# A change to a kernel

A Trainium2 kernel in raw Bass. Each change is traced through the code before it is run; then its result is given, and at the end why.

## The inputs

From the reference program:

~~~python
D_MODEL = 1024
BATCH = 1
SEQ = 512
DEPTH = 2
GRID_W = 64
CTX_LEN = 256
N_MIXERS = 3
RW_HEAD = 64
RW_HEADS = D_MODEL // RW_HEAD
RW_DECAY_LORA = 64
RW_AAA_LORA = 64
RW_GATE_LORA = 128
AT_HEAD = 128
AT_Q_HEADS = D_MODEL // AT_HEAD
AT_KV_HEADS = 2
Q_BLOCK = 128
ROPE_BASE = 10000.0
NA_HEAD = 64
NA_HEADS = D_MODEL // NA_HEAD
WIN_H = 8
WIN_W = 16
D_FF = -(-8 * D_MODEL // (3 * 256)) * 256
N_RWKV = len(range(0, DEPTH, N_MIXERS))
N_GQA = len(range(1, DEPTH, N_MIXERS))
N_NA = len(range(2, DEPTH, N_MIXERS))
RMS_EPS = 1e-6
LNX_EPS = 64e-5
NORM_EPS = 1e-12
kernel_name = "hybrid_rwkv7_gqa_natten_prefix_dit"
~~~

The reference program's inputs, by name, type and shape:

~~~text
x: float32 [1, 512, 1024]
c: float32 [1, 1024]
ctx: float32 [1, 256, 1024]
c_ctx: float32 [1024]
mod_w: float32 [2, 1024, 6144]
mod_b: float32 [2, 6144]
norm_mix: float32 [2, 1024]
norm_ffn: float32 [2, 1024]
ff_w1: float32 [2, 1024, 2816]
ff_w3: float32 [2, 1024, 2816]
ff_w2: float32 [2, 2816, 1024]
rw_mu: float32 [1, 6, 1024]
rw_wr: float32 [1, 1024, 1024]
rw_wk: float32 [1, 1024, 1024]
rw_wv: float32 [1, 1024, 1024]
rw_wo: float32 [1, 1024, 1024]
rw_w0: float32 [1, 2, 1024]
rw_w1: float32 [1, 2, 1024, 64]
rw_w2: float32 [1, 2, 64, 1024]
rw_a0: float32 [1, 2, 1024]
rw_a1: float32 [1, 2, 1024, 64]
rw_a2: float32 [1, 2, 64, 1024]
rw_g1: float32 [1, 1024, 128]
rw_g2: float32 [1, 128, 1024]
rw_kk: float32 [1, 1024]
rw_ka: float32 [1, 1024]
rw_rk: float32 [1, 16, 64]
rw_lnx_g: float32 [1, 1024]
rw_lnx_b: float32 [1, 1024]
at_wq: float32 [1, 1024, 1024]
at_wk: float32 [1, 1024, 256]
at_wv: float32 [1, 1024, 256]
at_wo: float32 [1, 1024, 1024]
at_gq: float32 [1, 128]
at_gk: float32 [1, 128]
na_wqkv: float32 [0, 1024, 3072]
na_wo: float32 [0, 1024, 1024]
na_gq: float32 [0, 64]
na_gk: float32 [0, 64]
na_rpb: float32 [0, 16, 15, 31]
~~~

## The kernel

This version passes the check below. Parts that the changes do not touch are left out, as marked.

~~~python
from contextlib import ExitStack
import numpy as np
import concourse.bass as bass
from concourse import mybir
F32 = mybir.dt.float32
F32R = mybir.dt.float32r
ALU = mybir.AluOpType
ACT = mybir.ActivationFunctionType
AX = mybir.AxisListType.X
P = 128
D = 1024
CT = D // P
# ... lines 13 to 16 left out
PAD = TOK + 1
# ... lines 18 to 50 left out
def signal(eng, ins, sem, value):
    ins.then_inc(sem, 1)
    eng.wait_ge(sem, value)
def need(eng, sem, n):
    if not isinstance(n, int) or n > 0:
        eng.wait_ge(sem, n)
# ... lines 57 to 76 left out
class Modulation:
    def __init__(self, c, ctx, d, name, deep, batches):
        sb = lambda n, s: ctx.enter_context(c.nc.sbuf_tensor(f"{name}_{n}", s, F32))
        sem = lambda n: ctx.enter_context(c.nc.semaphore(f"{name}_{n}"))
# ... lines 81 to 95 left out
    def load(self, sp, n, i):
        piece = 2 * (n - self.first) + i
        need(sp, self.product, piece - self.deep + 1)
# ... lines 99 to 101 left out
    def multiply(self, pe, n):
        batch = self.batch_of(n)
        slot = n - self.batches[batch][0]
        if slot == 0:
            need(pe, self.stored, batch - 1)
# ... lines 107 to 122 left out
    def copy(self, act, batch):
        act.wait_ge(self.product, 2 * (sum(self.batches[batch]) - self.first))
        need(act, self.turned, batch)
# ... lines 126 to 139 left out
def opening(c, d, a, spilled):
    nc = c.nc
    T = TOK // P
    with ExitStack() as ctx:
        sb = lambda n, s: ctx.enter_context(nc.sbuf_tensor(n, s, F32))
        sem = lambda n: ctx.enter_context(nc.semaphore(n))
# ... lines 146 to 175 left out
        with nc.Block() as block:
# ... lines 177 to 193 left out
            def _(pe):
# ... lines 195 to 203 left out
                def turn_raw(k):
                    need(pe, raw_copied, 2 * (k - 1))
                    turn_x(xt, k, raw_bank(k), turned)
                def turn_scaled(k):
                    need(pe, a_lat, k - 2)
                    need(pe, a_ctx, k - 2)
# ... lines 210 to 300 left out
class Norm:
    LATENT, CONTEXT = 4, 5
    def __init__(self, c, h, layer, kind, hi, lo, segs):
        self.c, self.nc, self.h, self.layer, self.kind, self.hi, self.lo, self.segs = c, c.nc, h, layer, kind, hi, lo, segs
# ... lines 305 to 366 left out
    def high(self, act, k):
        for q, (at, n) in enumerate(self.segs):
            act.wait_ge(self.normed, self.steps + len(self.segs) * k + q + 1)
            act.activation(self.hi[:, k, at:at + n], self.x[:, k % 3, at:at + n], ACT.Identity, bias=self.shift(k, at))\
                .then_inc(self.rounded, 1)
    def low(self, dve, k):
        for q, (at, n) in enumerate(self.segs):
            dve.wait_ge(self.rounded, self.steps + len(self.segs) * k + q + 1)
            dve.scalar_tensor_tensor(self.lo[:, k, at:at + n], self.x[:, k % 3, at:at + n], self.shift(k, at),
                                     self.hi[:, k, at:at + n].bitcast(F32), ALU.add, ALU.subtract).then_inc(self.rest, 1)
    def ready(self, pe, k):
        pe.wait_ge(self.rest, self.steps + len(self.segs) * (k + 1))
class SplitWeights:
    def __init__(self, c, ctx, name, k_tiles, units, loads, raw=None):
        sb = lambda n, dt: [ctx.enter_context(c.nc.sbuf_tensor(f"{name}_{n}{s}", [P, k_tiles, P], dt)) for s in range(2)]
        self.nc = c.nc
        self.raw, self.hi, self.lo = raw or sb("raw", F32), sb("hi", F32R), sb("lo", F32R)
        self.loaded, (self.rounded, self.rest, self.product) = c.weight_sems[0:2], c.weight_sems[2:5]
        self.at, self.loads = c.weight_units, c.weight_loads
        c.weight_units, c.weight_loads = c.weight_units + units, [c.weight_loads[s] + loads[s] for s in range(2)]
    def free(self, sp, n):
        need(sp, self.rest, self.at + n - 1)
    def load(self, sp, n, s, src):
        self.free(sp, n)
        sp.dma_start(self.raw[s][:, 0:src.shape[1], :], src).then_inc(self.loaded[s], 16)
    def round(self, act, n, s, pairs_before, k_tiles):
        act.wait_ge(self.loaded[s], 16 * (self.loads[s] + pairs_before + 1))
        need(act, self.product, self.at + n - 1)
        signal(act, self.nc.scalar.copy(self.hi[s][:, 0:k_tiles, :], self.raw[s][:, 0:k_tiles, :]), self.rounded,
               self.at + n + 1)
    def subtract(self, eng, n, s, k_tiles):
        eng.wait_ge(self.rounded, self.at + n + 1)
        signal(eng, eng.tensor_tensor(self.lo[s][:, 0:k_tiles, :], self.raw[s][:, 0:k_tiles, :],
                                                 self.hi[s][:, 0:k_tiles, :].bitcast(F32), ALU.subtract), self.rest,
               self.at + n + 1)
def blocks_of(segs):
    return ((0, HALF_TOK), (HALF_TOK, HALF_TOK)) if len(segs) == 2 else segs
def pieces_of(segs):
    if len(segs) == 2:
        return ((0, 0, 0, CTX, 1), (0, CTX, CTX, HALF_TOK - CTX, 0), (1, 0, HALF_TOK, HALF_TOK, 0))
    return ((0, 0, CTX, LAT, 0),)
def three_passes(pe, out, w, x, first, last, onto=False):
    for n, (a, b) in enumerate(((w[0], x[0]), (w[0], x[1]), (w[1], x[0]))):
        mm = pe.matmul(out, a, b, start=(first and n == 0), stop=(last and n == 2), skip_group_check=onto)
    return mm
def rwkv_inputs(c, d, a, xx, hidden, full, dram):
    nc = c.nc
    with ExitStack() as ctx:
        sb = lambda n, s, dt=F32: ctx.enter_context(nc.sbuf_tensor(n, s, dt))
        sem = lambda n: ctx.enter_context(nc.semaphore(n))
        w = SplitWeights(c, ctx, "proj", CT, 3 * (CT + 1), (15, 14))
        batches = [(n, min(MOD_SHARE, MOD_BLOCKS - n)) for n in range(MOD_EARLY, MOD_BLOCKS, MOD_SHARE)]
        mods = Modulation(c, ctx, d, "mod1", 3, batches)
        gains = sem("norm_gains")
        mix_hi = [sb(f"mix_hi{s}", [P, CT, PAD], F32R) for s in range(2)]
        mix_lo = [sb(f"mix_lo{s}", [P, CT, PAD], F32R) for s in range(2)]
        out = [sb(f"proj_out{s}", [P, TOK]) for s in range(2)]
        shifted, mixed, mix_rounded, mix_rest = (sem(n) for n in ("shifted", "mixed", "mix_rounded", "mix_rest"))
        factored, kept_part = sem("mix_factors"), sem("own_part")
        small_copied = sem("hidden_copied")
        evac_lat, evac_ctx, kept = sem("proj_lat_copied"), sem("proj_ctx_copied"), sem("rkv_stored")
        small = (d["rw_w1"][0].rearrange("e (k p) r -> p k e r", p=P),
                 d["rw_a1"][0].rearrange("e (k p) r -> p k e r", p=P),
                 d["rw_g1"][0].rearrange("(k p) r -> p k r", p=P))
        large = [d[n][0].rearrange("(k p) e -> p k e", p=P) for n in ("rw_wr", "rw_wk", "rw_wv")]
        MU = (0, 1, 2, 4, 3, 5)
        UNITS = 3 * (CT + 1)
        AHEAD = 6
        def mods_after(u):
            counts = [4 if n % (CT + 1) == CT else 1 for n in range(UNITS - 1)] + [0]
            first = MOD_EARLY + AHEAD + sum(counts[:u])
            return list(range(first, min(first + counts[u], MOD_BLOCKS)))
        class Unit:
            def __init__(self, first, i=0):
                if isinstance(i, int):
                    first, i = first + 2 * i, 0
                self.i, self.n, self.s = i, first + 2 * i, first % 2
                self.loads = first // 2 + i + (1 if first >= (CT, 2 * CT + 1)[self.s] else 0)
                self.first = first
            def plus(self, n):
                return Unit(self.first + n, self.i)
        def schedule(E):
            E.factors()
            for k in range(2):
                E.keep(k)
            for k in range(CT):
                E.mix(0, k, k % 2)
                if k + 2 < CT:
                    E.keep(k + 2)
                if k == 1:
                    E.split(Unit(0))
                if k < AHEAD:
                    E.mod_load(MOD_EARLY + k)
            between = {k + 1: MOD_EARLY + k for k in range(AHEAD)}
            for m in range(3):
                base = (CT + 1) * m
                for i in range(CT // 2):
                    for s in range(2):
                        u = Unit(base + s, i)
                        E.load(u.plus(2))
                        E.split(u.plus(1))
                        E.mix(2 * m + 1, 2 * i + s, s)
                        for n in mods_after(u.n):
                            E.mod_load(n)
                        E.product(u, 2 * m, 2 * i + s, between)
                        for n in between.values():
                            E.mod_rows(n)
                        between = {}
                        E.finish(u, m, 2 * i + s)
                        for n in mods_after(u.n):
                            E.mod(n)
                            E.mod_rows(n)
                u = Unit(base + CT)
                E.load(u.plus(2))
                E.split(u.plus(1))
                for n in mods_after(u.n):
                    E.mod_load(n)
                E.product(u, 2 * m + 1, CT, {})
                if m < 2:
                    for k in range(CT):
                        E.mix(2 * m + 2, k, k % 2)
                    between = {2 * i + 1: n for i, n in enumerate(mods_after(u.n))}
                E.finish_small(u, m)
        class Part:
            def nothing(self, *_):
                pass
            factors = keep = load = split = mix = product = finish = finish_small = mod = mod_rows = mod_load = nothing
        def column(t, k):
            return t[:, slice(k, k + 1) if isinstance(k, int) else bass.ds(k, 1), :].rearrange("p o t -> p (o t)")
        with nc.Block() as block:
            @block.sync
            def _(sp):
                class Sp(Part):
                    eng = sp
                    def load(self, u):
                        if isinstance(u.n, int) and u.n % (CT + 1) == CT and u.n < UNITS:
                            m = u.n // (CT + 1)
                            w.free(sp, u.n)
                            if m < 2:
                                for e in range(2):
                                    sp.dma_start(w.raw[u.s][:, :, 64 * e:64 * e + 64], small[m][:, :, e, :])\
                                        .then_inc(w.loaded[u.s], 16)
                            else:
                                sp.dma_start(w.raw[u.s][:], small[m]).then_inc(w.loaded[u.s], 16)
                        elif not isinstance(u.n, int) or u.n < UNITS:
                            m, tile = self.where(u)
                            cols = slice(tile * P, tile * P + P) if isinstance(tile, int) else bass.ds(tile * P, P)
                            w.load(sp, u.n, u.s, large[m][:, :, cols])
                    def where(self, u):
                        if isinstance(u.n, int):
                            return u.n // (CT + 1), u.n % (CT + 1)
                        m = (u.first - 2) // (CT + 1)
                        return m, u.n - m * (CT + 1)
                    def mod_load(self, n):
                        for i in range(2):
                            mods.load(sp, n, i)
                    def finish(self, u, m, tile):
                        sp.wait_ge(evac_lat, CT * m + tile + 1)
                        sp.wait_ge(evac_ctx, CT * m + tile + 1)
                        sp.dma_start(column(dram[m], tile), out[u.s][:]).then_inc(kept, 16)
                Sp().load(Unit(0))
                Sp().load(Unit(1))
                schedule(Sp())
                sp.wait_ge(kept, 16 * 3 * CT)
                sp.wait_ge(mix_rest, 6 * CT)
                sp.dma_start(full[0][:, 0:TOK], dram[1][:, 0, :]).then_inc(c.first_loaded, 16)
                for n, low in enumerate(("rw_w2", "rw_a2")):
                    sp.dma_start(full[1][:, n * P:(n + 1) * P], d[low][0].rearrange("e r n -> (e r) n")[:, 0:P])\
                        .then_inc(c.first_loaded, 16)
            @block.tensor
            def _(pe):
                class Pe(Part):
                    eng = pe
                    def product(self, u, q, tile, between):
                        pe.wait_ge(w.rest, w.at + u.n + 1)
                        m, static = q // 2, isinstance(tile, int)
                        if static and tile == 1:
                            need(pe, small_copied, len(PAD_PIECES) * m)
                        else:
                            done = CT * m + (0 if static and tile == 0 else tile - 1)
                            need(pe, evac_lat, done)
                            need(pe, evac_ctx, done)
                        first = static and tile in (0, CT)
                        for k in range(CT):
                            if first:
                                pe.wait_ge(mix_rest, CT * q + k + 1)
                            for b, (at, width) in enumerate(PAD_BLOCKS):
                                mm = three_passes(pe, c.bank[2 * u.s + b][:, 0:width], (w.hi[u.s][:, k, :], w.lo[u.s][:, k, :]),
                                                  (mix_hi[q % 2][:, k, at:at + width], mix_lo[q % 2][:, k, at:at + width]),
                                                  k == 0, k == CT - 1)
                            if k == CT - 1:
                                mm.then_inc(w.product, 1)
                            if k in between:
                                self.mod(between[k])
                    def mod(self, n):
                        mods.multiply(pe, n)
                        if mods.opens(n) and n > MOD_EARLY:
                            mods.turn(pe, mods.batch_of(n) - 1)
                schedule(Pe())
                mods.turn(pe, len(batches) - 1)
            @block.vector
            def _(dve):
                v = nc.vector
                class Dve(Part):
                    eng = dve
                    def factors(self):
                        first = c.par[:, PMU + 8 * MU[0]:PMU + 8 * MU[0] + CT]
                        v.tensor_scalar(c.par[:, PKEEP:PKEEP + CT], first, -1.0, 1.0, ALU.mult, ALU.add).then_inc(factored, 1)
                        signal(dve, v.tensor_scalar(c.par[:, PHALF:PHALF + CT], first, 0.5, None, ALU.mult), factored, 2)
                    def neighbours(self, k):
                        signal(dve, v.tensor_tensor(xx[:, k, :], a[:, k, 0:PAD], a[:, k, 2:PAD + 2], ALU.add), shifted, k + 1)
                    def shift(self, k):
                        signal(dve, v.scalar_tensor_tensor(xx[:, k, :], xx[:, k, :], 0.5, a[:, k, 1:PAD + 1], ALU.mult,
                                                           ALU.subtract), shifted, CT + k + 1)
                    def mod_rows(self, n):
                        if mods.opens(n) and n > MOD_EARLY:
                            mods.store(dve, mods.batch_of(n) - 1)
                    def split(self, u):
                        if not isinstance(u.n, int) or u.n < UNITS:
                            w.subtract(dve, u.n, u.s, CT)
                    def mix(self, q, k, s):
                        if q == 0:
                            self.neighbours(k)
# ... lines 590 to 595 stand in the diff
                        if q in (2, 4) and isinstance(k, int) and k == 0:
                            dve.wait_ge(w.product, w.at + (CT + 1) * (q // 2) - 1)
                        m = CT * q + k
# ... lines 599 to 604 stand in the diff
                        signal(dve, v.tensor_copy(out[u.s][:, HALF_TOK:TOK], c.bank[2 * u.s + 1][:, 0:HALF_TOK]), evac_lat,
                               CT * m + tile + 1)
                schedule(Dve())
                mods.store(dve, len(batches) - 1)
                dve.wait_ge(mods.stored, len(batches))
                for l in range(2):
                    for kind, base in ((0, PNM), (1, PNF)):
                        for r in range(2):
                            if l or kind:
                                mods.gain(v, l, kind, base, r).then_inc(gains, 1)
            @block.scalar
            def _(act):
                class Act(Part):
                    eng = act
                    def split(self, u):
                        if not isinstance(u.n, int) or u.n < UNITS:
                            w.round(act, u.n, u.s, u.loads, CT)
                    def keep(self, k):
                        if k == 0:
                            act.wait_ge(factored, 2)
                        need(act, mix_rest, k - 1)
                        nc.scalar.activation(full[k % 2][:], a[:, k, 1:PAD + 1], ACT.Identity, scale=c.par[:, PKEEP + k:PKEEP + k + 1])\
                            .then_inc(kept_part, 1)
                    def mix(self, q, k, s):
                        m = CT * q + k
                        act.wait_ge(mixed, m + 1)
                        signal(act, nc.scalar.copy(column(mix_hi[q % 2], k), full[s][:]), mix_rounded, m + 1)
                    def finish(self, u, m, tile):
                        act.wait_ge(w.product, w.at + u.n + 1)
                        need(act, kept, 16 * (CT * m + tile - 1))
                        for b, src, dst, width in PAD_PIECES[0:2]:
                            ins = nc.scalar.copy(out[u.s][:, dst:dst + width], c.bank[2 * u.s][:, src:src + width])
                        signal(act, ins, evac_ctx, CT * m + tile + 1)
                    def finish_small(self, u, m):
                        act.wait_ge(w.product, w.at + u.n + 1)
                        f = (ACT.Tanh, ACT.Copy, ACT.Sigmoid)[m]
                        for b, src, dst, width in PAD_PIECES:
                            nc.scalar.activation(hidden[:, m, dst:dst + width], c.bank[2 * u.s + b][:, src:src + width], f)\
                                .then_inc(small_copied, 1)
                    def mod_rows(self, n):
                        if mods.closes(n):
                            mods.copy(act, mods.batch_of(n))
                schedule(Act())
            @block.gpsimd
            def _(pool):
# ... lines 650 to 656 stand in the diff
                schedule(Pool())
GROUP = 4
PER_PAIR = NCH // GROUP
GROUPS = CT * PER_PAIR
class Group:
    def __init__(self, g):
        self.g, self.t, self.j = g, g // PER_PAIR, g % PER_PAIR
        self.third, self.parity, self.pair = g % 3, g % 2, self.t % 2
        self.lowest = (GROUP * self.j, (0, 8, 4)[self.j])
    def chunk(self, q, e):
        return self.lowest[e] + (q if e == 0 else GROUP - 1 - q)
    def step(self, q):
        return GROUP * self.g + q
class Uses:
    def __init__(self):
        self.total, self.number, self.key = {}, {}, {}
    def take(self, kind, *key):
        n = self.total[kind] = self.total.get(kind, -1) + 1
        self.number[(kind,) + key], self.key[kind, n] = n, key
        return n
    def of(self, kind, *key):
        return self.number[(kind,) + key]
def recurrence(c, d, dram, hidden, full):
    nc = c.nc
    with ExitStack() as ctx:
        sb = lambda n, s: ctx.enter_context(nc.sbuf_tensor(n, s, F32))
        sem = lambda n: ctx.enter_context(nc.semaphore(n))
        b_in = [[sb(f"b{s}{e}", [P, TOK]) for e in range(2)] for s in range(2)]
        k_in = [[sb(f"k{s}{e}", [P, TOK]) for e in range(2)] for s in range(2)]
        ar = [[sb(f"ar{s}{e}", [P, NCH, 2, CH]) for e in range(2)] for s in range(2)]
        r_s, v_s = ([sb(f"{n}_pair{s}", [P, TOK]) for s in range(2)] for n in "rv")
        k_s = [full[0][:, 0:TOK], sb("k_pair1", [P, TOK])]
        lora_w = [full[1][:, 0:2 * P].rearrange("p (m n) -> p m n", m=2), sb("lora_w1", [P, 2, P])]
        gate_w = sb("gate_w", [P, D])
        ep = [sb(f"ep{e}", [P, NCH, CH + 1]) for e in range(2)]
        sig, cum = ([sb(f"{n}{e}", [P, TOK]) for e in range(2)] for n in ("sig", "cum"))
        kk, tmp = sb("kk", [P, TOK]), sb("tmp", [P, TOK])
        norm_k, norm_y = sb("norm_k", [P, 2 * (TOK // P)]), sb("norm_y", [P, 2 * (TOK // P)])
        bonus = [sb(f"bonus{s}", [P, TOK]) for s in range(2)]
        ends = [sb(f"ends{s}", [P, 2, NCH]) for s in range(2)]
        y_sb, y_sq, gated = sb("y_sb", [P, TOK]), sb("y_sq", [P, TOK]), sb("gated", [P, TOK])
        ident, centre = sb("ident_heads", [P, CH]), sb("centre_heads", [P, CH])
        level_mask, score_mask = sb("level_mask", [P, LEVELS, 2, CH]), sb("score_mask", [P, 2, 2, CH])
        keep = sb("keep", [P, TOK])
        diag = [sb(f"diag{s}", [P, 2, GROUP, CH]) for s in range(2)]
        sc_b, sc_k = ([sb(f"sc_{n}{s}", [P, GROUP, 2, 2, CH]) for s in range(3)] for n in "bk")
        tok = [sb(f"tok{s}", [P, 2, 2 * GROUP, CH]) for s in range(3)]
        vtok = [sb(f"vtok{s}", [P, NCH, CH]) for s in range(2)]
        inv = [sb(f"inverse{s}", [P, 2 * GROUP, CH]) for s in range(3)]
        inv_s = [sb(f"inverse_swapped{s}", [P, GROUP, CH]) for s in range(2)]
        inv_t = [sb(f"inverse_t{s}", [P, 2 * GROUP, CH]) for s in range(2)]
        t_sb = [sb(f"t_sb{s}", [P, 2 * GROUP, CH]) for s in range(2)]
        lvl = [[sb(f"lvl{s}{n}", [P, 2 * GROUP, CH]) for n in range(2)] for s in range(2)]
        rhs, u_sb = sb("rhs", [P, 2, CH]), sb("u_sb", [P, 2, CH])
        state = [sb(f"state{q}", [P, 2, CH]) for q in range(2)]
        tables, keep_loaded, masks_loaded, stored = (sem(n) for n in ("head_tables", "keep_loaded", "masks_loaded", "pair_stored"))
        gate_loaded = sem("gate_weights_loaded")
        first_loaded = c.first_loaded
        slices = [sem(f"slices_loaded{s}") for s in range(2)]
        features = {e: sem(f"{e}_features_done") for e in ("pe", "act", "dve", "pool")}
        diag_ready, scores, masked = sem("diag_ready"), sem("scores"), sem("scores_masked")
        turned, tok_copied = sem("bkv_turned"), sem("bkv_copied")
        lvl_ready, t_ready, t_copied, x_ready, x_added, x_turned, x_swapped = (sem(n) for n in (
            "level_masked", "t_product", "t_copied", "x_products", "x_added", "x_turned", "x_swapped"))
        level0_done = sem("level0_done")
# ... lines 722 to 727 left out
        before = lambda e: ep[0][:, :, 0:CH] if e == 0 else ep[1][:, :, 1:]
# ... lines 729 to 1032 left out
        with nc.Block() as block:
# ... lines 1034 to 1076 left out
            def _(pe):
                class Pe(Part):
# ... lines 1079 to 1166 left out
                    def chain_ready(self, G, q):
                        need(pe, s_done, G.step(q) - 1)
# ... lines 1169 to 1225 left out
                    def u(self, G, q, following):
# ... lines 1227 to 1230 left out
                        if values:
                            need(pe, y_opened, m + 1 - (m + NCH) // NCH)
# ... lines 1233 to 1340 left out
            def _(dve):
                v = nc.vector
                class Dve(Part):
                    def mask(self, G, i):
                        dve.wait_ge(scores, self.use.of("score", G.g, i) + 1)
                        need(dve, y_ready, GROUP * (G.g - 3) + 2 * i + 2)
# ... lines 1347 to 1368 left out
                    def update(self, G, q):
# ... lines 1370 to 1374 left out
                        else:
                            dve.wait_ge(s_done, m)
                            for e in range(2):
                                n = G.chunk(q, e)
                                ins = v.scalar_tensor_tensor(new[:, e, :], old[:, e, :], ends[G.pair][:, e, n:n + 1],
                                                             bank[:, 256 + e * CH:256 + e * CH + CH], ALU.mult, ALU.add)
                        ins.then_inc(s_done, 1)
                    def feature(self, t, name):
# ... lines 1383 to 1401 left out
                        elif name == "kk_scale":
                            after(dve, use, t, "kk_spread")
                            after(dve, use, t - 1, "b_gate0", "b_gate1")
                            ins = v.scalar_tensor_tensor(kk[:], k_s[s][:], col(PKK, t), tokens_of(side(use, t, "kk_spread")),
                                                         ALU.mult, ALU.mult)
                        elif name == "bonus_product":
# ... lines 1408 to 1410 left out
                            ins = v.scalar_tensor_tensor(tmp[:], tmp[:], col(PRK, t), r_s[s][:], ALU.mult, ALU.mult)
                        elif name in ("b_grow0", "b_grow1"):
                            e = int(name[6])
                            after(dve, use, t, f"b_gate{e}", f"growth{e}")
                            ins = v.tensor_tensor(b_in[s][e][:], b_in[s][e][:], sig[e][:], ALU.mult)
                        elif name in ("k_grow0", "k_grow1"):
                            e = int(name[6])
                            after(dve, use, t, "k_sum", f"growth{e}")
                            ins = v.tensor_tensor(k_in[s][e][:], k_in[s][e][:], sig[e][:], ALU.mult)
                        elif name in ("a_decay0", "a_decay1"):
                            e = int(name[7])
                            after(dve, use, t, "kk_scale", f"through{e}")
                            need(dve, y_ready, NCH * (t - 1))
                            ins = v.scalar_tensor_tensor(ar[s][e][:, :, 0, :], chunks(kk), -1.0, before(e), ALU.mult, ALU.mult)
                        elif name in ("b_gate0", "b_gate1"):
                            e = int(name[6])
                            after(dve, use, t, f"key_gate{e}", "kk_scale")
                            ins = v.tensor_tensor(b_in[s][e][:], b_in[s][e][:], kk[:], ALU.mult)
                        elif name in ("k_gate0", "k_gate1"):
                            e = int(name[6])
                            after(dve, use, t, f"key_gate{e}")
                            ins = v.tensor_tensor(k_in[s][e][:], k_in[s][e][:], k_s[s][:], ALU.mult)
                        elif name == "k_sum":
                            after(dve, use, t, "k_gate0", "k_gate1", "kk_sum")
                            ins = v.tensor_tensor(tmp[:], k_in[s][0][:], k_in[s][1][:], ALU.add)
                        elif name in ("r_decay0", "r_decay1"):
# ... lines 1437 to 1439 left out
                            ins = v.tensor_tensor(ar[s][e][:, :, 1, :], chunks(r_s[s]), through(e), ALU.mult)
# ... lines 1441 to 1444 left out
                        elif name == "bonus":
                            after(dve, use, t, "bonus_sum")
                            ins = v.tensor_tensor(bonus[s][:], tokens_of(side(use, t, "bonus_sum")), v_s[s][:], ALU.mult)
# ... lines 1448 to 1450 left out
                        elif name == "y_scale":
                            after(dve, use, t, "y_spread")
                            ins = v.scalar_tensor_tensor(y_sb[:], y_sb[:], col(PLG, t), tokens_of(side(use, t, "y_spread")),
                                                         ALU.mult, ALU.mult)
                        elif name == "y_bonus":
                            after(dve, use, t, "y_scale")
                            ins = v.scalar_tensor_tensor(y_sb[:], y_sb[:], col(PLB, t), bonus[s][:], ALU.add, ALU.add)
                        elif name == "gated":
                            after(dve, use, t, "gate", "y_bonus")
                            need(dve, stored, 16 * t)
                            ins = v.tensor_tensor(gated[:], y_sb[:], tokens_of(side(use, t, "gate")), ALU.mult)
# ... lines 1462 to 1473 left out
            def _(act):
                a = nc.scalar
                class Act(Part):
                    def keys_copy(self, G):
                        act.wait_ge(turned, self.use.of("turn", "keys", G.g) + 1)
                        need(act, y_ready, GROUP * (G.g - 2))
                        a.copy(tok[G.third][:].rearrange("p i n t -> p (i n t)"), work(self.use, "keys", G.g)[:]).then_inc(tok_copied, 1)
                    def values_copy(self, G):
                        act.wait_ge(turned, self.use.of("turn", "values", G.g) + 1)
                        need(act, y_ready, NCH * (G.t - 1))
# ... lines 1484 to 1552 left out
            def _(pool):
                g = nc.gpsimd
                class Pool(Part):
                    def diag(self, G):
# ... lines 1557 to 1560 left out
                        for e in range(2):
                            at = G.lowest[e]
                            ins = g.tensor_tensor(diag[G.parity][:, e], ident[:].unsqueeze(1).to_broadcast([P, GROUP, CH]),
# ... lines 1564 to 1579 left out
                    def feature(self, t, name):
# ... lines 1581 to 1583 left out
                        if name in ("b_gate0", "b_gate1"):
                            e = int(name[6])
                            after(pool, use, t, f"key_gate{e}", "kk_scale")
                            ins = g.tensor_tensor(b_in[s][e][:], b_in[s][e][:], kk[:], ALU.mult)
                        elif name in ("k_gate0", "k_gate1"):
                            e = int(name[6])
                            after(pool, use, t, f"key_gate{e}")
                            ins = g.tensor_tensor(k_in[s][e][:], k_in[s][e][:], k_s[s][:], ALU.mult)
                        elif name == "k_sum":
                            after(pool, use, t, "k_gate0", "k_gate1", "kk_sum")
                            ins = g.tensor_tensor(tmp[:], k_in[s][0][:], k_in[s][1][:], ALU.add)
                        elif name in ("r_decay0", "r_decay1"):
                            e = int(name[7])
                            after(pool, use, t, f"through{e}")
                            need(pool, y_ready, NCH * (t - 1))
                            ins = g.tensor_tensor(ar[s][e][:, :, 1, :], chunks(r_s[s]), through(e), ALU.mult)
                            if e == 1:
                                after(pool, use, t, "through0")
                                need(pool, s_done, NCH * (t - 1))
# ... lines 1603 to 1608 left out
def dense(c, name, weight, hi, lo, segs, h, layer, gate_row, norm, from_dram=None, raw=None):
# ... lines 1610 to 1613 left out
    with ExitStack() as ctx:
# ... lines 1615 to 1622 left out
        with nc.Block() as block:
# ... lines 1624 to 1637 left out
            def _(pe):
                def pair(i):
                    for s in range(2):
                        n = 2 * i + s
                        pe.wait_ge(w.rest, w.at + n + 1)
                        need(pe, added, ns * (n - 1))
                        for k in range(CT):
                            if from_dram and isinstance(i, int) and s == 0:
                                pe.wait_ge(x_lo, k + 1)
                            for q, (at, width) in enumerate(blocks):
                                mm = three_passes(pe, c.bank[2 * s + q][:, 0:width], (w.hi[s][:, k, :], w.lo[s][:, k, :]),
                                                  (hi[:, k, at:at + width], lo[:, k, at:at + width]),
# ... lines 1650 to 1653 left out
            def _(act):
                def pair(i):
                    for s in range(2):
                        w.round(act, 2 * i + s, s, i, CT)
                        if from_dram and isinstance(i, int):
                            act.wait_ge(x_loaded[s], 16)
                            for k in range(4 * s, 4 * s + 4):
                                signal(act, nc.scalar.copy(hi[:, k, at0:TOK], whole[:, k, at0:TOK]), x_hi, k + 1)
# ... lines 1662 to 1673 left out
            def _(dve):
# ... lines 1675 to 1682 left out
                def pair(i):
                    for s in range(2):
                        w.subtract(dve, 2 * i + s, s, CT)
                        if from_dram and isinstance(i, int):
                            for k in range(4 * s, 4 * s + 4):
                                dve.wait_ge(x_hi, k + 1)
                                signal(dve, nc.vector.tensor_tensor(lo[:, k, at0:TOK], whole[:, k, at0:TOK],
                                                                    hi[:, k, at0:TOK].bitcast(F32), ALU.subtract), x_lo, k + 1)
# ... lines 1691 to 1700 left out
def feed_forward(c, d, h, hi, lo, layer, segs, norm, following=None):
# ... lines 1702 to 1708 left out
    with ExitStack() as ctx:
        sb = lambda n, s: ctx.enter_context(nc.sbuf_tensor(f"{name}_{n}", s, F32))
        sem = lambda n: ctx.enter_context(nc.semaphore(f"{name}_{n}"))
# ... lines 1712 to 1727 left out
        with nc.Block() as block:
# ... lines 1729 to 1742 left out
            def _(pe):
                def first_tile():
                    for k in range(CT):
                        norm.ready(pe, k)
                        for s in range(2):
                            if k == 0:
                                pe.wait_ge(w.rest, w.at + s + 1)
                            for q, (at, width) in enumerate(blocks):
                                mm = three_passes(pe, c.bank[2 * s + q][:, 0:width], (w.hi[s][:, k, :], w.lo[s][:, k, :]),
                                                  (hi[:, k, at:at + width], lo[:, k, at:at + width]), k == 0, k == CT - 1)
                            if k == CT - 1:
                                mm.then_inc(w.product, 1)
                def tile(half, m, parity):
                    if isinstance(m, int) and half == 0:
                        return first_tile()
                    for s in range(2):
                        pe.wait_ge(w.rest, w.at + UNITS * half + 2 * m + s + 1)
                        for k in range(CT):
                            for q, (at, width) in enumerate(blocks):
                                mm = three_passes(pe, c.bank[4 * parity + 2 * s + q][:, 0:width],
                                                  (w.hi[s][:, k, :], w.lo[s][:, k, :]),
                                                  (hi[:, k, at:at + width], lo[:, k, at:at + width]),
                                                  k == 0, k == CT - 1)
                        mm.then_inc(w.product, 1)
                def outputs(half, j):
                    for s in range(2):
# ... lines 1769 to 1771 left out
                        for k in range(HT):
# ... lines 1773 to 1776 left out
                            for q, (at, width) in enumerate(blocks):
                                g = slice(at - at0, at - at0 + width)
                                mm = three_passes(pe, c.bank[4 + 2 * s + q][:, 0:width],
                                                  (w.hi[s][:, k, :], w.lo[s][:, k, :]),
# ... lines 1781 to 1786 left out
            def _(act):
                def finish(half, m, parity, s):
                    t = HT * half + m
                    if s == 0:
# ... lines 1791 to 1794 left out
                        signal(act, ins, activated, t + 1)
                    else:
                        act.wait_ge(multiplied, t + 1)
                        at = bass.ds(m, 1) if not isinstance(m, int) else slice(m, m + 1)
                        signal(act, nc.scalar.copy(g_hi[:, at, :].rearrange("p o t -> p (o t)"), prod[:]),
# ... lines 1800 to 1824 left out
            def _(pool):
                for s in range(2):
                    w.subtract(pool, s, s, CT)
# ... lines 1828 to 1834 left out
            def _(dve):
                def multiply(half, m, parity):
# ... lines 1837 to 1839 left out
                    for q, (at, width) in enumerate(blocks):
                        g = slice(at - at0, at - at0 + width)
                        ins = nc.vector.tensor_tensor(prod[:, g], c.bank[4 * parity + 2 + q][:, 0:width], silu[:, g], ALU.mult)
                    signal(dve, ins, multiplied, t + 1)
# ... lines 1844 to 1846 left out
                    signal(dve, nc.vector.tensor_tensor(flat(g_lo), prod[:], flat(g_hi).bitcast(F32), ALU.subtract),
# ... lines 1848 to 1856 left out
                def tile(half, m, parity):
                    for s in range(2):
                        if not isinstance(m, int) or half:
                            w.subtract(dve, UNITS * half + 2 * m + s, s, CT)
# ... lines 1861 to 1872 left out
                def outputs(half, j):
                    for s in range(2):
                        w.subtract(dve, UNITS * half + UP + 2 * j + s, s, HT)
# ... lines 1876 to 1903 left out
def feed_forward_seven(c, d, h, hi, lo, norm, following):
# ... lines 1905 to 1927 left out
    with ExitStack() as ctx:
        sb = lambda n, s, dt=F32: ctx.enter_context(nc.sbuf_tensor(f"ffn0_{n}", s, dt))
        sem = lambda n: ctx.enter_context(nc.semaphore(f"ffn0_{n}"))
# ... lines 1931 to 1965 left out
        def right(name, k):
            pair = (hi, lo) if name[0] == "B" else (t_hi, t_lo)
# ... lines 1968 to 1970 left out
        def g_of(j):
            if j % 2:
                return even(hi[:])[:, :, H:TOK], even(lo[:])[:, :, H:TOK]
# ... lines 1974 to 2105 left out
        with nc.Block() as block:
# ... lines 2107 to 2127 left out
            def _(pe):
                class Pe(Part):
# ... lines 2130 to 2140 left out
                    def plain_first(self):
                        norm.sums(pe)
                        norm.spread(pe)
                        for k in range(CT):
                            norm.ready(pe, k)
                            for i in range(2):
# ... lines 2147 to 2149 left out
                                for b in range(2):
                                    mm = three_passes(pe, c.bank[2 * i + b][:, 0:H], self.weights(x, k // 2),
                                                      (hi[:, k, b * H:b * H + H], lo[:, k, b * H:b * H + H]), k == 0, k == CT - 1)
# ... lines 2153 to 2270 left out
            def _(pool):
                for n in range(SLOTS):
                    x = pieces[n]
                    pool.wait_ge(rounded, n + 1)
                    nc.gpsimd.tensor_tensor(w_lo[n][:], source(x), w_hi[n][:].bitcast(F32), ALU.subtract).then_inc(rest, 1)
# ... lines 2276 to 2281 left out
            def _(dve):
                v = nc.vector
                class Dve(Part):
                    def low(self, x):
# ... lines 2286 to 2289 left out
                        v.tensor_tensor(w_lo[x.n % SLOTS][:, k, :], source(x), w_hi[x.n % SLOTS][:, k, :].bitcast(F32), ALU.subtract)\
                            .then_inc(rest, 1)
                    def sum(self, unit, item, name):
# ... lines 2293 to 2296 left out
                        elif name == "S2":
                            dve.wait_ge(summed, self.of("sum", unit, "S1"))
                            a, b, op = sums[:, 0], block("A11"), ALU.subtract
                        elif name == "S3":
                            a, b, op = block("A11"), block("A21"), ALU.subtract
                        else:
                            dve.wait_ge(summed, self.of("sum", unit, "S2"))
                            a, b, op = block("A12"), sums[:, 1], ALU.subtract
# ... lines 2305 to 2316 left out
                    def combine_operand(self, term):
# ... lines 2318 to 2328 left out
                        signal(dve, v.tensor_tensor(out, a, b, ALU.subtract), t_made, MADE.index(term) + 1)
                    def split_operand(self, term):
                        dve.wait_ge(t_rounded, TERMS.index(term) + 1)
                        v.tensor_tensor(term_of(t_lo, term), term_of(y, term), term_of(t_hi, term).bitcast(F32), ALU.subtract)\
# ... lines 2333 to 2348 left out
                    def g_low(self, j):
                        dve.wait_ge(g_rounded, j + 1)
                        v.tensor_tensor(g_of(j)[1], prod[:], g_of(j)[0].bitcast(F32), ALU.subtract).then_inc(g_rest, 1)
# ... lines 2352 to 2378 left out
def qkv(c, d, h, hi, lo, q, k, v, norm):
# ... lines 2380 to 2382 left out
    with ExitStack() as ctx:
        sb = lambda n, s: ctx.enter_context(nc.sbuf_tensor(n, s, F32))
        sem = lambda n: ctx.enter_context(nc.semaphore(n))
# ... lines 2386 to 2414 left out
        with nc.Block() as block:
# ... lines 2416 to 2426 left out
            def _(pe):
                norm.sums(pe)
                norm.spread(pe)
                for kt in range(CT):
# ... lines 2431 to 2433 left out
                    for t in range(TOK // P):
                        at = slice(t * P, t * P + P)
                        mm = three_passes(pe, c.bank[V_BANKS[t]][:, 0:KVD], (hi[:, kt, at], lo[:, kt, at]),
# ... lines 2437 to 2440 left out
                def step(n, s, i=None):
                    if there(n):
                        pe.wait_ge(w.rest, w.at + n + 1)
                        need(pe, copied, n - 1)
                        for kt in range(CT):
                            for at, width in segs_of(n):
                                mm = three_passes(pe, c.bank[2 * s + (at > 0)][:, 0:width], (w.hi[s][:, kt, :], w.lo[s][:, kt, :]),
                                                  (hi[:, kt, at:at + width], lo[:, kt, at:at + width]),
                                                  kt == 0, kt == CT - 1)
                        mm.then_inc(w.product, 1)
                    if there(n - 1):
                        pe.wait_ge(squared, n)
                        need(pe, rooted, n - 1)
# ... lines 2454 to 2457 left out
                    if there(n - 2):
# ... lines 2459 to 2461 left out
                        need(pe, rotated, n - 2)
# ... lines 2463 to 2468 left out
            def _(act):
# ... lines 2470 to 2477 left out
                for t in range(TOK // P):
                    act.wait_ge(v_product, t + 1)
                    signal(act, nc.scalar.copy(v[:, t, :], c.bank[V_BANKS[t]][:, 0:KVD]), v_copied, t + 1)
                def step(n, s, i=None):
                    if not isinstance(n, int) or n + 1 < NH:
                        w.round(act, n + 1, 1 - s, pair_of(n, s, i), CT)
                    if there(n - 1):
                        act.wait_ge(summed, n)
                        need(act, normed, n - 1)
# ... lines 2487 to 2490 left out
                    if there(n):
                        act.wait_ge(w.product, w.at + n + 1)
                        need(act, rotated, n - 1)
                        need(act, summed, n - 1)
                        for at, width in segs_of(n):
                            ins = nc.scalar.copy(raw[s][:, at:at + width], c.bank[2 * s + (at > 0)][:, 0:width])
                        signal(act, ins, copied, n + 1)
# ... lines 2498 to 2501 left out
            def _(pool):
                for n, part in enumerate((first, second)):
                    pool.wait_ge(v_rounded, n + 1)
                    nc.gpsimd.tensor_tensor(wv_lo[:, part, :], wv[:, part, :], wv_hi[:, part, :].bitcast(F32), ALU.subtract)\
                        .then_inc(v_rest[n], 1)
                w.subtract(pool, 0, 0, CT)
                def step(n, s, i=None):
                    if not isinstance(n, int) or n + 1 < NH:
                        w.subtract(pool, n + 1, 1 - s, CT)
                steps(pool, step)
            @block.vector
            def _(dve):
                order = Order(dve, order_sem)
                v_ = nc.vector
                def step(n, s, i=None):
                    if there(n - 2):
# ... lines 2518 to 2529 left out
                        signal(dve, v_.tensor_tensor(o, o, turned[:], ALU.add), rotated, n - 1)
                    if there(n - 1):
# ... lines 2532 to 2536 left out
                        signal(dve, v_.scalar_tensor_tensor(x[:, at:], x[:, at:], c.par[:, gain:gain + 1], std[:, at:],
# ... lines 2538 to 2546 left out
def attend(c, q, k, v, o_hi, o_lo, following, raw):
# ... lines 2548 to 2554 left out
    with ExitStack() as ctx:
        sb = lambda n, s: ctx.enter_context(nc.sbuf_tensor(n, s, F32))
        sem = lambda n: ctx.enter_context(nc.semaphore(n))
# ... lines 2558 to 2567 left out
        with nc.Block() as block:
# ... lines 2569 to 2573 left out
            def _(pe):
                def score(n):
                    h, at = n // QT, n % QT * P
                    need(pe, expd, n - 1)
# ... lines 2578 to 2581 left out
                def values(h, first, last):
                    if first == 0:
                        pe.wait_ge(copied, QT * (h + 1))
                        need(pe, out_rest, h - 1)
# ... lines 2586 to 2590 left out
                def turn(n):
                    pe.wait_ge(scaled, n + 1)
                    need(pe, copied, n)
# ... lines 2594 to 2613 left out
            def _(act):
                def exponentials(n):
                    act.wait_ge(maxed, n + 1)
                    need(act, turned, n - 2)
                    nc.scalar.activation(prob[n % 3][:], scores_of(n), ACT.Exp, scale=SCALE, bias=nmx[:, n % 3:n % 3 + 1],
                                         accum_out=den[:, n % 3:n % 3 + 1]).then_inc(expd, 1)
                def copy(n):
                    h, at = n // QT, n % QT * P
                    act.wait_ge(turned, n + 1)
                    need(act, out_ready, h - 1)
                    signal(act, nc.scalar.copy(pt[h % 2][:, :, at:at + P].rearrange("p (b s) t -> p b s t", b=2),
                                               c.banks[:, 4:6, 0:HALF].rearrange("p b (s t) -> p b s t", t=P)), copied, n + 1)
                def output(h):
                    act.wait_ge(out_ready, h + 1)
                    signal(act, nc.scalar.copy(o_hi[:, h, :], out_bank(h)), out_rounded, h + 1)
# ... lines 2629 to 2639 left out
            def _(dve):
                step = Order(dve, order)
                v_ = nc.vector
                def largest(n):
# ... lines 2644 to 2646 left out
                    signal(dve, v_.tensor_scalar(nmx[:, s:s + 1], mx[:, s:s + 1], -SCALE, None, ALU.mult), maxed, n + 1)
                def scale(n):
# ... lines 2649 to 2651 left out
                    signal(dve, v_.tensor_scalar(prob[s][:], prob[s][:], rec[:, s:s + 1], None, ALU.mult), scaled, n + 1)
                def rest(h):
                    dve.wait_ge(out_rounded, h + 1)
                    signal(dve, v_.tensor_tensor(o_lo[:, h, :], out_bank(h), o_hi[:, h, :].bitcast(F32), ALU.subtract),
# ... lines 2656 to 2696 left out
def backbone(nc, d, out):
    with ExitStack() as ctx:
# ... lines 2699 to 2716 left out
        with nc.sbuf_tensor("hidden", [P, 3, TOK], F32) as hidden, nc.sbuf_tensor("mix_full0", [P, PAD], F32) as full0, \
                nc.sbuf_tensor("mix_full1", [P, PAD], F32) as full1:
            full = (full0, full1)
            with nc.sbuf_tensor("shifted", [P, CT, PAD], F32) as xx, nc.sbuf_tensor("normed", [P, CT, PAD + 2], F32) as a:
                opening(c, d, a, spill)
                rwkv_inputs(c, d, a, xx, hidden, full, rkv_dram)
            recurrence(c, d, rkv_dram, hidden, full)
        h = c.sb("residual_stream", [P, CT, TOK])
        c.norm_x, c.norm_acc, c.norm_rows = c.sb("norm_x", [P, 3, TOK]), c.sb("norm_squares", [P, TOK]), c.sb("norm_rows", [P, CT])
        with wide("operand_hi", F32R) as hi, wide("operand_lo", F32R) as lo:
            norms = [Norm(c, h, layer, kind, hi, lo, segs) for layer, kind, segs in ((0, 1, both), (1, 0, both), (1, 1, latent))]
            dense(c, "rwkv_out", d["rw_wo"][0], hi, lo, both, h, 0, 16, norms[0], from_dram=(rkv_dram[3], spill))
            feed_forward_seven(c, d, h, hi, lo, norms[0], norms[1])
            with nc.sbuf_tensor("att_out_raw0", [P, CT, P], F32) as raw0, nc.sbuf_tensor("att_out_raw1", [P, CT, P], F32) as raw1:
                with nc.sbuf_tensor("q_heads", [P, HEADS, LAT], F32) as q, nc.sbuf_tensor("k_heads", [P, KV_HEADS, TOK], F32) as k, \
                        nc.sbuf_tensor("v_rows", [P, TOK // P, KV_HEADS * P], F32) as v:
                    qkv(c, d, h, hi, lo, q, k, v, norms[1])
                    attend(c, q, k, v, hi[:, :, CTX:TOK], lo[:, :, CTX:TOK],
                           d["at_wo"][0].rearrange("(k p) e -> p k e", p=P), (raw0, raw1))
                dense(c, "att_out", d["at_wo"][0], hi, lo, latent, h, 1, 16, norms[2], raw=(raw0, raw1))
            feed_forward(c, d, h, hi, lo, 1, latent, norms[2])
# ... lines 2738 to 2782 left out
~~~

## The check

Each version is built for the chip and then run in the instruction-level simulator with its race detector on. The run must end, and the outputs must be finite and agree with the reference within bounds. A version can fail by a data race, a semaphore race, a deadlock, NaN or inf, wrong values, a read of memory that it has not written, or a refusal by the build. The simulator fills memory that was never written with NaN and refuses most reads of bytes that still belong to an earlier tile. The race detector takes semaphore waits and drains, with what follows from them, as order. Queue order serves between TensorE's matmuls and transposes, except in the row-tile case below; on another engine it does not order a compute instruction's write after an earlier compute instruction's read, whatever the distance. It also counts as data races, when nothing orders them, two engines on one PSUM bank and 32-partition quadrant, reads included; two matmuls from different row tiles of one tiling mode into one bank and quadrant; and two Pool instructions in which different Q7 cores both read or both write the same 16 partitions, the cores being counted from each operand's start partition. A wait on an engine's compute instruction covers its earlier compute instructions. Most reads of SBUF or PSUM bytes last written under another tensor's name are refused, padding included.

## Change 1, to the kernel above

~~~diff
--- before.py
+++ after.py
@@ -590,6 +590,7 @@
                             dve.wait_ge(kept_part, k + 1)
                             signal(dve, v.scalar_tensor_tensor(full[s][:], xx[:, k, :], c.par[:, PHALF + k:PHALF + k + 1],
                                                                full[s][:], ALU.mult, ALU.add), mixed, k + 1)
+                            self.lows(q, k)
                             return
                         if q == 1:
                             self.shift(k)
@@ -599,6 +600,16 @@
                         need(dve, mix_rest, m - 1)
                         signal(dve, v.scalar_tensor_tensor(full[s][:], xx[:, k, :], c.par[:, bass.ds(PMU + 8 * MU[q] + k, 1)],
                                                            a[:, k, 1:PAD + 1], ALU.mult, ALU.add), mixed, m + 1)
+                        if q % 2 == 0:
+                            self.lows(q, k)
+                    def lows(self, q, k):
+                        for n in ([k - 1] if k else []) + ([k] if k == CT - 1 else []):
+                            m = CT * q + n
+                            dve.wait_ge(mix_rounded, m + 1)
+                            need(dve, mix_rest, m)
+                            hi = column(mix_hi[0], n)
+                            signal(dve, v.tensor_tensor(column(mix_lo[0], n), full[n % 2][:], hi.bitcast(F32), ALU.subtract),
+                                   mix_rest, m + 1)
                     def finish(self, u, m, tile):
                         dve.wait_ge(w.product, w.at + u.n + 1)
                         need(dve, kept, 16 * (CT * m + tile - 1))
@@ -650,7 +661,10 @@
                 class Pool(Part):
                     eng = pool
                     def mix(self, q, k, s):
+                        if q % 2 == 0:
+                            return
                         m = CT * q + k
+                        pool.wait_ge(mix_rest, m)
                         pool.wait_ge(mix_rounded, m + 1)
                         signal(pool, nc.gpsimd.tensor_tensor(column(mix_lo[q % 2], k), full[s][:],
                                                              column(mix_hi[q % 2], k).bitcast(F32), ALU.subtract), mix_rest, m + 1)
~~~

### Trace

1. The diff, hunk by hunk.
 - Hunk 1: in `Dve.mix`, q == 0 branch, `self.lows(q, k)` follows the `mixed` signal, before `return`.
 - Hunk 2: at the end of `Dve.mix`, `lows` is called for even q. The new method `lows` reads `full[n % 2]` and `mix_hi[0]`, writes `mix_lo[0]` column n, waits on `mix_rounded` and increments `mix_rest`.
 - Hunk 3: `Pool.mix` returns for even q. For odd q it gains `pool.wait_ge(mix_rest, m)`.

2. Which item each `lows` call handles. The list is `([k - 1] if k else []) + ([k] if k == CT - 1 else [])`, with CT = 8. k = 0 gives nothing, k = 1 gives item 0, k = 4 gives item 3, and k = 7 gives items 6 and 7. Each of the 8 columns is done once, one call late. The values of `mix_rest` are 8q+1 to 8q+8, with no gap.

3. Operands. The output is `column(mix_lo[0], n)`, an F32R SBUF tensor [P, CT, PAD]. The inputs are `full[n % 2]` [P, PAD] and `mix_hi[0]` bitcast to F32, the same three operands that Pool took. All are SBUF, which VectorE may read and write. n is a Python int, because the even q loops in `schedule` are `range(CT)`. Even q means buffer 0, which agrees with `q % 2`. `full[n % 2]` agrees with `s`, since those calls pass `k % 2`. The builder has nothing new to refuse here.

4. Is `full[s]` overwritten before the late subtraction reads it? For q = 2, k = 4: m = 20, and `need(dve, mix_rest, m - 1)` asks for 19, that is items 16 to 18. `full[0]` last held item 18, which is covered. The previous `lows` raised `mix_rest` to 19 and waited through `signal`. Item 19 sits in `full[1]` and is untouched until k = 5, which asks for 20. That suspicion closes on the `need` line.

5. Crossing between engines for the count. Pool for q = 1, k = 0: m = 8, `pool.wait_ge(mix_rest, 8)` needs all of q = 0, which `lows(0, 7)` reaches by its last item. Pool then waits `mix_rounded` 9 and raises `mix_rest` to 9. For q = 2, k = 0, DVE waits `mix_rest` 15, and `lows` for item 16 comes at k = 1 with `need(dve, mix_rest, 16)`, so Pool's item 15 is in. Increments from two engines are thus ordered, each engine waiting for the preceding value. No semaphore race is seen here.

6. Now the waiters on `mix_rest` in q = 0. `Act.keep(k)` has `need(act, mix_rest, k - 1)`. `schedule` runs `keep(0)` and `keep(1)` first, then for each k: `mix(0, k)`, `keep(k + 2)`, and at k == 1 `split(Unit(0))`. Each engine walks this order in its own queue.
 - Trip k = 0, Act: `keep(0)`, `keep(1)` need nothing (values -1 and 0). `mix(0, 0)` waits `mixed` 1, copies, `mix_rounded` = 1. `keep(2)` needs `mix_rest` 1.
 - Trip k = 0, DVE: after the unchanged earlier work, waits `kept_part` 1, writes `full[0]`, `mixed` = 1, `lows(0, 0)` does nothing. `mix_rest` stays 0.
 - Trip k = 1, DVE: waits `kept_part` 2, which `keep(1)` gave. `mixed` = 2. `lows(0, 1)` waits `mix_rounded` 1, already there, and gives `mix_rest` = 1.
 - Act then passes `keep(2)` (`kept_part` = 3), runs `mix(0, 1)` on `mixed` 2, and `mix_rounded` = 2.
 The one-trip lag holds up so far.

7. Does `keep(3)` get its value? In trip k = 1 Act next issues `keep(3)`: `need(act, mix_rest, 3 - 1)` waits for 2. Value 2 is item 1's low part, and only `lows(0, 2)`, inside DVE's `mix(0, 2)`, produces it. Pool, which formerly produced it independently, now returns for q = 0 under `if q % 2 == 0: return`.

8. Can DVE reach `mix(0, 2)`? After `mix(0, 1)` its `keep` and `mod_load` are `nothing`, but `if k == 1: E.split(Unit(0))` stands between. `Dve.split` has u.n = 0, below UNITS = 27, so it calls `w.subtract(dve, 0, 0, CT)`, whose first line is `eng.wait_ge(self.rounded, self.at + n + 1)`, that is at + 1.

9. Who raises `rounded` to at + 1? `SplitWeights.round`, called from `Act.split` with unit 0. In Act's queue this comes after `keep(3)`, since `E.keep(k + 2)` precedes the `E.split` in the trip. The Act queue stands at `keep(3)` waiting for `mix_rest` >= 2, so the rounding is never issued. The Trainium skill's big-picture page says each engine has its own instruction stream and engines meet only through semaphores, so a wait at the head of Act's stream holds the rounding behind it.

10. Is there another source that breaks the ring? `rounded` for this unit comes from no other printed line; Sp only loads, Pool's `Part` methods outside `mix` are not shown overriding `split` in the hunk, and a Pool subtraction would raise `rest`, not `rounded`. `mix_rest` in q = 0 is raised only in `lows`. The initial counts cannot help: `mix_rest` is a fresh semaphore of this `ExitStack`, and `at` already counts the units of earlier stages. The ring is DVE waits `rounded` → Act's `split(Unit(0))` → behind `keep(3)` → `mix_rest` 2 → DVE's `mix(0, 2)` → behind DVE's `subtract`. It depends on no timing.

11. Remaining places, briefly. In later even phases Act has no `keep`. For q = 2, DVE `mix(2, k)` and Act `mix(2, k)` run with no split between them, and `finish_small` follows all of them; the lag of one closes there, the last item being done at k = 7. Pool's added wait for odd q is met in order by its own previous `signal` or by DVE. No further fault appears.

12. Weighing. Operands, buffers and counts are sound, and the accesses to `full`, `mix_hi` and `mix_lo` before the stall are ordered by `kept_part`, `mixed`, `mix_rounded` and `mix_rest`. The circular wait at k = 1 of the first mix is certain on every schedule and precedes any output of this block. The forecast is that Act stops at `keep(3)` and DVE at the first weight subtraction, and the run never ends.

Verdict before the run: it deadlocks (chance of passing: 3 in 100).

### Result

The version deadlocked.

~~~text
DeadlockException: Deadlock detected!
simulate(): machine quiescent with 9 timeline(s) still parked — deadlock:
  Core 0: PL waits for DVE, DVE waits for ACT, ACT waits for PL.
  The program has branches, so an instruction said to be still to come may never run.
  Core 0: PL is stuck at I-3436 (EventSemaphore, just before kernel.py:669): mix_rest (Sem160) is 1 and must be >= 8. DVE I-2590 (TensorTensor, kernel.py:611) would add 1, but comes 5 instructions after I-2581, where DVE is stuck; 46 more instructions would add to it.
  Core 0: DVE is stuck at I-2581 (TensorTensor, kernel.py:399): weights_rounded (Sem113) is 0 and must be >= 1. ACT I-3044 (TensorCopy, kernel.py:395) would add 1, but comes 1 instruction after I-3042, where ACT is stuck; 64 more instructions would add to it.
  Core 0: ACT is stuck at I-3042 (Activation, kernel.py:637): mix_rest (Sem160) is 1 and must be >= 2. PL I-3437 (TensorTensor, kernel.py:669) would add 1, but comes 1 instruction after I-3436, where PL is stuck; 46 more instructions would add to it.
  Core 0: SP is stuck at I-477 (DMACopy, kernel.py:100): mod1_product (Sem152) is 0 and must be >= 1. PE I-772 (Matmult, kernel.py:112) would add 1, but comes 16 instructions after I-754, where PE is stuck; 75 more instructions would add to it.
  Core 0: PE is stuck at I-754 (EventSemaphore, just bef
~~~

## Trying a fix

Steps 7 to 10 found this fault: ACT's `mix_rest` >= 2 is `keep(3)`, and DVE's `weights_rounded` >= 1 is `w.subtract` for `Unit(0)`. A repair must issue ACT's rounding before `keep(3)`; swapping them in `schedule` keeps the one-item lag.

~~~diff
--- before.py
+++ after.py
@@ -452,8 +452,8 @@
             for k in range(CT):
                 E.mix(0, k, k % 2)
+                if k == 1:
+                    E.split(Unit(0))
                 if k + 2 < CT:
                     E.keep(k + 2)
-                if k == 1:
-                    E.split(Unit(0))
                 if k < AHEAD:
                     E.mod_load(MOD_EARLY + k)
~~~

ACT now rounds `Unit(0)` after `mix(0, 1)`, needing only its load. DVE then passes the subtraction, reaches `mix(0, 2)` with `kept_part` 3 and raises `mix_rest` to 2 for `keep(3)`. Later trips have no split between `keep` and the next mix, and counts, buffers and space stay the same. The remaining risk is a later race or wait hidden by this stall, though the handovers between DVE and Pool look ordered. Chance of passing: 90 in 100.

The patched version passed the check.

The pass confirms that the ring is gone and that the counts between DVE and Pool hold; the patched version was not run on a chip. The patch cures the fault and keeps the whole change. It gives up issuing `keep(3)` ahead of the first weight rounding. "A repair must issue ACT's rounding before `keep(3)`" is too strong: raising `mix_rest` to 2 on DVE before its `subtract` would open the ring too.

## Why change 1 failed

Each engine runs its own instruction stream and meets the others through semaphores, as the code and the Trainium skill's big-picture page show. An increment is therefore held back by every wait ahead of it in its own queue.

Before the change, Pool's own queue made item 1 after `mix_rounded` 2, independent of VectorE's `split`. Pool's own stall is a consequence of the ring, since its next increment could only follow value 8. A chip would hang too (not run), since no timing opens the ring.

The trace in hindsight. The forecast was right, and steps 7 to 10 decided it.

Step 10's remark that "`at` already counts the units of earlier stages" is misleading: the message's >= 1 for unit 0 gives `at` = 0, so there are no earlier units to count. The ring is unaffected. That remark rested on a starting value that is not printed; no deciding step rested on left-out lines.

Step 2's "one call late" does not hold for item 7, which `lows(q, 7)` handles in its own call, as the same step lists; no verdict turned on it.

Step 11 looked past the stall and called Pool's added wait met. That holds only once the ring is open, and the forecast did not list Pool, which the result shows parked at `pool.wait_ge(mix_rest, m)`. The patched version passed with the operands, the reuse of `full` and the counts of steps 3 to 5 unchanged, so these satisfy the check.

To carry over. When work that raises a semaphore moves to another engine's queue or later in its own, list the waits now ahead of it there, and check that none depends, directly or through other engines, on work queued behind a wait that needs this very increment.
